# A change to a kernel

A Trainium2 kernel in Tile. Each change is traced through the code before it is run; then its result is given, and at the end why.

## The inputs

From the reference program:

~~~python
D_MODEL = 1024
BATCH = 1
SEQ = 1024
DEPTH = 1
D_MIX = D_MODEL
HG_HEADS = 4
HG_DK = 128
HG_DV = 128
HG_WIDTH = HG_HEADS * HG_DV
HG_CHUNK = 64
SG_GROUPS = 4
SG_CH = 128
SG_WIDTH = SG_GROUPS * SG_CH
SG_CHUNK = 128
IN_COLS = 3 * HG_HEADS * HG_DK + HG_WIDTH + 2 * SG_WIDTH
SPLIT_POINTS = (HG_HEADS * HG_DK, 2 * HG_HEADS * HG_DK, 2 * HG_HEADS * HG_DK + HG_WIDTH,
                2 * HG_HEADS * HG_DK + 2 * HG_WIDTH)
MOE_GROUPS = 4
MOE_EXPERTS_PER_GROUP = 8
MOE_EXPERTS = MOE_GROUPS * MOE_EXPERTS_PER_GROUP
MOE_TOP_K = 2
MOE_HIDDEN = 512
MOE_BLOCK = 128
ALPHA = (2.0 * DEPTH) ** 0.25
BETA = (8.0 * DEPTH) ** -0.25
LN_EPS = 1e-5
RMS_EPS = 1e-6
kernel_name = "hymba_hgrn2_gmlp_hiermoe_deepnorm_adaln"
_first_inputs = setup_inputs
_narrow_inputs = setup_inputs
~~~

The reference program's inputs, by name, type and shape:

~~~text
x: float32 [1, 1024, 1024]
c: float32 [1, 1024]
w_ada: float32 [1, 1024, 6144]
b_ada: float32 [1, 6144]
w_in: float32 [1, 1024, 3072]
lb_logits: float32 [2, 512]
hg_norm_w: float32 [1, 128]
sg_ln_g: float32 [1, 512]
sg_ln_b: float32 [1, 512]
sg_w: float32 [1, 4, 128, 128]
sg_b: float32 [1, 4, 128]
w_out: float32 [1, 1024, 1024]
ln1_g: float32 [1, 1024]
ln1_b: float32 [1, 1024]
router_group_w: float32 [1, 1024, 4]
router_group_b: float32 [1, 4]
router_expert_w: float32 [1, 4, 1024, 8]
router_expert_b: float32 [1, 4, 8]
w_up: float32 [1, 32, 1024, 1024]
w_down: float32 [1, 32, 512, 1024]
ln2_g: float32 [1, 1024]
ln2_b: float32 [1, 1024]
~~~

## The kernel

This version passes the check below.

~~~python
from collections import deque
from contextlib import ExitStack
import concourse.bass as bass
import concourse.tile as tile
from concourse import mybir
from concourse.bass import ds
from concourse._compat import with_exitstack
F32 = mybir.dt.float32
F32R = mybir.dt.float32r
BF16 = mybir.dt.bfloat16
I32 = mybir.dt.int32
U32 = mybir.dt.uint32
U8 = mybir.dt.uint8
AF = mybir.ActivationFunctionType
OP = mybir.AluOpType
AX = mybir.AxisListType
PSUM = bass.MemoryType.PSUM
ALPHA = 2.0 ** 0.25
LN_EPS = 1e-5
RMS_EPS = 1e-6
P = 128
T = 1024
D = 1024
NH = 4
HALF = 512
NE = 32
RING = 26
NS = 6
LEAD = 3
COLS = [slice(0, 512), slice(512, 1024)]
@with_exitstack
def tile_hybrid_moe_layer(
    ctx: ExitStack, tc: tile.TileContext,
    x: bass.AP, c: bass.AP, w_ada: bass.AP, b_ada: bass.AP, w_in: bass.AP, lb_logits: bass.AP,
    hg_norm_w: bass.AP, sg_ln_g: bass.AP, sg_ln_b: bass.AP, sg_w: bass.AP, sg_b: bass.AP,
    w_out: bass.AP, ln1_g: bass.AP, ln1_b: bass.AP, rg_w: bass.AP, rg_b: bass.AP,
    re_w: bass.AP, re_b: bass.AP, w_up: bass.AP, w_down: bass.AP, ln2_g: bass.AP, ln2_b: bass.AP,
    out: bass.AP,
):
    nc = tc.nc
    V, S, G, PE = nc.vector, nc.scalar, nc.gpsimd, nc.tensor
    dram = ctx.enter_context(tc.tile_pool(name="dram", bufs=1, space=bass.MemoryType.DRAM))
    const = ctx.enter_context(tc.tile_pool(name="const", bufs=1))
    keep = ctx.enter_context(tc.tile_pool(name="keep", bufs=1))
    y0a, y0b, y1a, uu_, vn_ = (keep.tile([P, 2048], F32, name=n) for n in ("y0a", "y0b", "y1a", "uu", "vn"))
    mixer = ExitStack()
    p1 = mixer.enter_context(tc.tile_pool(name="p1", bufs=1, reuse_waits="tile"))
    proj = ExitStack()
    p2 = proj.enter_context(tc.tile_pool(name="p2", bufs=1, reuse_waits="tile"))
    ps = proj.enter_context(tc.tile_pool(name="ps", bufs=4, space=PSUM, reuse_waits="tile"))
    ctx.enter_context(tc.manual_schedule())
    pools = [ps]
    def acc():
        return pools[0].tile([P, 512], F32, name="acc")
    def sm(shape=(P, 512)):
        return pools[0].tile(list(shape), F32, name="sm")
    def cst(shape, dt, name):
        return const.tile(shape, dt, name=name)
    def halves(t):
        return [t[:, 0:1024], t[:, 1024:2048]]
    def row_bcast(ap, n):
        return bass.AP(tensor=ap.tensor, offset=ap.offset, ap=[[0, P], [1, n]])
    def load(dst, src):
        nc.sync.dma_start(dst, src)
    QP, KS, Fg, TL, Vv_, gs_ = (p1.tile([P, 2048], F32, name=n) for n in ("QP", "KS", "Fg", "TL", "Vv", "gs"))
    vec = [p1.tile([P, 1024], F32, name=f"vec{i}") for i in range(5)]
    wct = p1.tile([P, NH, P], F32, name="wct")
    sgc = p1.tile([P, NH, P], F32, name="sgc")
    g2p = cst([P, 1024], F32, "g2p")
    xf = x[0]
    wada, win, wout = w_ada[0], w_in[0], w_out[0]
    wup, wdown = w_up[0], w_down[0]
    h2d = dram.tile([T, D], F32, name="h2d")
    xad = dram.tile([T, D], F32, name="xad")
    yd = dram.tile([2 * T, D], F32, name="yd")
    small = uu_[0:40, 1536:1664]
    load(small[0:8], c[0].rearrange("(k p) -> k p", p=P))
    load(small[8:24], b_ada[0, 0:2048].rearrange("(g p) -> g p", p=P))
    load(small[24:32], lb_logits.rearrange("r (h p) -> (r h) p", p=P))
    load(small[32:36], sg_ln_g[0].rearrange("(g p) -> g p", p=P))
    load(small[36:40], sg_ln_b[0].rearrange("(g p) -> g p", p=P))
    xstage = [vec[0:4], halves(Fg) + halves(y0b)]
    adav = wada.rearrange("(k p) n -> p k n", p=P)
    def x_tile(half, k):
        return xstage[half][k // 2].rearrange("p (j i n) -> p j i n", j=2, i=4)[:, k % 2]
    def x_load(half, k):
        load(x_tile(half, k), xf[half * HALF:(half + 1) * HALF, k * P:(k + 1) * P].rearrange("(i p) n -> p i n", p=P))
    def ada1_tile(j):
        return (TL, Vv_, gs_, KS)[j % 4].rearrange("p (k a n) -> p k a n", k=8, a=2)
    def ada1_load(j):
        for a in range(2):
            load(ada1_tile(j)[:, :, a], adav[:, :, a * 1024 + j * P:a * 1024 + (j + 1) * P])
    wraw = [p2.tile([P, 2, 512], F32, name=f"wr{k}") for k in range(3)]
    Ab = [p2.tile([P, 4, P], F32, name=f"Ab{i}") for i in range(4)]
    KT = p2.tile([P, 4, P], F32, name="KT")
    St = [p2.tile([P, 4, P], F32, name=f"St{i}") for i in range(2)]
    sq = p2.tile([P, 4, P], F32, name="sq")
    ya = p2.tile([P, 4, P], F32, name="ya")
    gnw = p2.tile([P, P], F32, name="gnw")
    whi = [p2.tile([P, 2, 512], F32R, name=f"whi{k}") for k in range(2)]
    wlo = [p2.tile([P, 2, 512], F32R, name=f"wlo{k}") for k in range(2)]
    hTh = [p2.tile([P, 512], F32R, name=f"hTh{k}") for k in range(8)]
    hTl = [p2.tile([P, 512], F32R, name=f"hTl{k}") for k in range(8)]
    units = [(half, b, kc) for half in range(2) for b in (0, 1, 2, 3, 5, 4) for kc in range(4)]
    def w_load(u):
        if u < len(units):
            half, b, kc = units[u]
            load(wraw[u % 3], win[kc * 256:(kc + 1) * 256, b * 512:(b + 1) * 512].rearrange("(j p) n -> p j n", p=P))
    def w_split(u):
        if u < len(units):
            S.activation(whi[u % 2], wraw[u % 3], AF.Copy)
            (G if u % 3 == 2 or u < 3 else V).tensor_tensor(wlo[u % 2], wraw[u % 3], whi[u % 2], op=OP.subtract)
    for j in range(4):
        ada1_load(j)
        x_load(0, j)
        if j % 2:
            w_load(j // 2)
    jp = uu_[:, 0:P].bitcast(I32)
    G.iota(jp, pattern=[[1, P]], base=0, channel_multiplier=-1)
    ident = cst([P, P], F32, "ident")
    V.tensor_scalar(ident, jp, 0.0, None, op0=OP.is_equal)
    ones = cst([P, P], F32, "ones")
    V.memset(ones, 1.0)
    ptr = sm((P, 40))
    PE.transpose(ptr, small, ident[0:40, 0:40])
    sv = cst([P, 40], F32, "sv")
    V.tensor_copy(sv, ptr)
    cact = cst([P, 8], F32, "cact")
    S.activation(cact, sv[:, 0:8], AF.Silu)
    bias1 = sv[:, 8:24].rearrange("p (a k) -> p a k", a=2)
    V.tensor_scalar(bias1[:, 1], bias1[:, 1], 1.0, None, op0=OP.add)
    lng, lnb = sv[:, 32:36], sv[:, 36:40]
    ss = cst([P, 2, 8], F32, "ss")
    sh1, sc1 = ss[:, 0], ss[:, 1]
    def ada1_sum(j):
        w = ada1_tile(j)
        ac = y1a[:, 1024 * (j % 2):1024 * (j % 2) + 512].rearrange("p (c n) -> p c n", c=2)
        for k in range(8):
            wk = w[:, k].rearrange("p a n -> p (a n)")
            if k < 2:
                V.tensor_scalar(ac[:, k], wk, cact[:, k:k + 1], None, op0=OP.mult)
            else:
                V.scalar_tensor_tensor(ac[:, k % 2], wk, cact[:, k:k + 1], ac[:, k % 2], op0=OP.mult, op1=OP.add)
        return ac
    def ada1_turn(ac):
        p = sm((P, 2))
        for a in range(2):
            for k in range(2):
                PE.matmul(p[:, a:a + 1], ac[:, k, a * P:(a + 1) * P], ones[:, 0:1], start=k == 0, stop=k == 1)
        return p
    def h_turn(half, k):
        p = sm()
        for i in range(4):
            PE.transpose(p[:, i * P:(i + 1) * P], x_tile(half, k)[:, i], ident)
        return p
    htmp = [vec[4][:, sl] for sl in COLS]
    def h_hi(k, p):
        S.activation(hTh[k], p, AF.Identity, bias=sh1[:, k:k + 1], scale=sc1[:, k:k + 1])
        S.activation(htmp[k % 2], p, AF.Identity, bias=sh1[:, k:k + 1], scale=sc1[:, k:k + 1])
    def h_lo(k):
        V.tensor_tensor(hTl[k], htmp[k % 2], hTh[k], op=OP.subtract)
    def h_split(k, p):
        h_hi(k, p)
        h_lo(k)
    Vv, gs, vn, uu = (t.rearrange("p (c n) -> p c n", c=4) for t in (Vv_, gs_, vn_, uu_))
    yA = [y0a.rearrange("p (k t) -> p k t", k=4), y1a.rearrange("p (k t) -> p k t", k=4)]
    yB = [y0b.rearrange("p (k t) -> p k t", k=4), uu]
    t128 = cst([P, 16], F32, "t128")
    rms = cst([P, 8, 4], F32, "rms")
    lb = cst([P, 4], F32, "lb")
    oml = cst([P, 4], F32, "oml")
    masks = [cst([P, 64], U8, f"mask{lv}") for lv in range(7)]
    def chd(t):
        return t.rearrange("p (c h t) -> p c h t", c=4, h=4)
    def tl(lv, pair):
        if lv == 0:
            t, o, n = Fg, 0, 2048
        elif lv < 7:
            t, o, n = TL, 2048 - (4096 >> lv), 2048 >> lv
        else:
            t, o, n = t128, 0, 16
        return t[:, o + pair * (n // 2):o + (pair + 1) * (n // 2)]
    def diag(c4):
        p = sm((P, 4, P))
        for hd in range(4):
            PE.matmul(p[:, hd], chd(KS)[:, c4, hd], chd(QP)[:, c4, hd], start=True, stop=True)
        V.tensor_tensor(Ab[c4], p, ident[:, None, :].to_broadcast([P, 4, P]), op=OP.mult)
        if c4 % 2:
            sl = slice((c4 // 2) * 1024, (c4 // 2 + 1) * 1024)
            V.tensor_tensor(QP[:, sl], QP[:, sl], Fg[:, sl], op=OP.mult)
    def level(lv, c4):
        h = 1 << lv
        nb = 64 // h
        p = sm((P, 4, nb, h))
        for hd in range(4):
            PE.matmul(p[:, hd], chd(KS)[:, c4, hd],
                      chd(QP)[:, c4, hd].rearrange("p (b two i) -> p b two i", two=2, i=h)[:, :, 1, :],
                      start=True, stop=True)
        V.copy_predicated(Ab[c4].rearrange("p d (b two i) -> p d b two i", two=2, i=h)[:, :, :, 1, :],
                          masks[lv].rearrange("p (b i) -> p b i", i=h)[:, None].to_broadcast([P, 4, nb, h]), p)
        if c4 % 2:
            pr = c4 // 2
            sl = slice(pr * 1024, (pr + 1) * 1024)
            tv = tl(lv, pr).rearrange("p (b two) -> p b two", two=2)
            n2 = 512 >> lv
            qv = QP[:, sl].rearrange("p (b two i) -> p b two i", two=2, i=h)[:, :, 1, :]
            kv = KS[:, sl].rearrange("p (b two i) -> p b two i", two=2, i=h)[:, :, 0, :]
            V.tensor_tensor(qv, qv, tv[:, :, 0:1].to_broadcast([P, n2, h]), op=OP.mult)
            V.tensor_tensor(kv, kv, tv[:, :, 1:2].to_broadcast([P, n2, h]), op=OP.mult)
            V.tensor_tensor(tl(lv + 1, pr), tv[:, :, 0], tv[:, :, 1], op=OP.mult)
    def hgrn_items():
        items = [lambda c4=c4: diag(c4) for c4 in range(4)]
        for lv in range(7):
            items += [lambda lv=lv, c4=c4: level(lv, c4) for c4 in range(4)]
        return items
    def rooted(f):
        roots.add(f)
        return f
    roots = set()
    def out_items(half):
        def turn_k(c4):
            pk = sm((P, 4, P))
            for hd in range(4):
                PE.transpose(pk[:, hd], chd(KS)[:, c4, hd], ident)
            S.activation(KT, pk, AF.Copy)
        def mix(c4):
            cg = half * 4 + c4
            p = sm((P, 4, P))
            for hd in range(4):
                PE.matmul(p[:, hd], Ab[c4][:, hd], Vv[:, c4, hd * P:(hd + 1) * P], start=True, stop=cg == 0)
                if cg > 0:
                    PE.matmul(p[:, hd], chd(QP)[:, c4, hd], St[cg % 2][:, hd], start=False, stop=True)
            r = rms[:, cg]
            S.activation(ya, p, AF.Copy)
            S.activation(sq, p, AF.Square)
            V.tensor_reduce(r, sq, axis=AX.X, op=OP.add)
            V.tensor_scalar(r, r, 1.0 / P, RMS_EPS, op0=OP.mult, op1=OP.add)
            S.activation(r, r, AF.Sqrt)
        def state(c4):
            cg = half * 4 + c4
            pn = sm((P, 4, P))
            for hd in range(4):
                PE.matmul(pn[:, hd], KT[:, hd], Vv[:, c4, hd * P:(hd + 1) * P], start=True, stop=True)
            sn = St[(cg + 1) % 2]
            if cg == 0:
                V.tensor_copy(sn, pn)
            else:
                for hd in range(4):
                    V.scalar_tensor_tensor(sn[:, hd], St[cg % 2][:, hd], t128[:, c4 * 4 + hd:c4 * 4 + hd + 1],
                                           pn[:, hd], op0=OP.mult, op1=OP.add)
        def scale(c4):
            r = rms[:, half * 4 + c4]
            V.reciprocal(r, r)
            V.tensor_tensor(ya, ya, r[:, :, None].to_broadcast([P, 4, P]), op=OP.mult)
            V.tensor_tensor(ya, ya, gs[:, c4].rearrange("p (h v) -> p h v", h=4), op=OP.mult)
        def turn_y(c4):
            pt = sm((P, 4, P))
            for hd in range(4):
                PE.transpose(pt[:, hd], ya[:, hd], ident)
            S.activation(yA[half][:, :, c4 * P:(c4 + 1) * P], pt, AF.Copy)
        last = half == 1
        items = []
        for c4 in range(5):
            if c4:
                items.append(lambda c4=c4: scale(c4 - 1))
            if c4 < 4 and not (last and c4 == 3):
                items.append(lambda c4=c4: turn_k(c4))
            else:
                items.append(lambda: None)
            if c4:
                items.append(lambda c4=c4: turn_y(c4 - 1))
            if c4 < 4:
                items.append(rooted(lambda c4=c4: mix(c4)))
                if not (last and c4 == 3):
                    items.append(lambda c4=c4: state(c4))
                else:
                    items.append(lambda: None)
        return items
    vst = cst([P, 4, 6], F32, "vst")
    vmv = cst([P, 4, 2], F32, "vmv")
    def gmlp_norms():
        def stats():
            for i in range(4):
                V.bn_aggr(vmv[:, i], vst[:, i])
            sd = vmv[:, :, 1]
            V.tensor_scalar(sd, sd, LN_EPS, None, op0=OP.add)
            S.activation(sd, sd, AF.Sqrt)
        def norm():
            sd = vmv[:, :, 1]
            V.reciprocal(sd, sd)
            for i in range(4):
                V.tensor_scalar(vn[:, i], vn[:, i], vmv[:, i, 0:1], vmv[:, i, 1:2], op0=OP.subtract, op1=OP.mult)
        return [rooted(stats), norm]
    def gmlp_mixes(half):
        def mix(c4):
            p = sm((P, 4, P))
            for g in range(4):
                PE.matmul(p[:, g], vn[:, c4, g * P:(g + 1) * P], wct[:, g], start=True, stop=True)
            t = gs[:, c4 % 2].rearrange("p (h t) -> p h t", h=4)
            for g in range(4):
                V.scalar_tensor_tensor(t[:, g], p[:, g], lng[:, g:g + 1], sgc[:, g], op0=OP.mult, op1=OP.add)
            sl = slice(c4 * P, (c4 + 1) * P)
            G.tensor_tensor(yB[half][:, :, sl], t, uu[:, :, sl], op=OP.mult)
        return [lambda c4=c4: mix(c4) for c4 in range(4)]
    def ada2_load(i):
        k, j = divmod(i, 4)
        load(halves(y1a)[i % 2], wada[k * P:(k + 1) * P, 2048 + j * 1024:3072 + j * 1024])
    def ada2_step(i):
        k, j = divmod(i, 4)
        w = halves(y1a)[i % 2]
        if i < 4:
            S.activation(vec[j], w, AF.Copy, scale=cact[:, k:k + 1])
        elif j:
            S.activation(w, w, AF.Copy, scale=cact[:, k:k + 1])
            G.tensor_tensor(vec[j], vec[j], w, op=OP.add)
        else:
            V.scalar_tensor_tensor(vec[j], w, cact[:, k:k + 1], vec[j], op0=OP.mult, op1=OP.add)
        if i + 2 < 32:
            ada2_load(i + 2)
    def ada2_row(j):
        return halves(uu_)[j % 2][0:1, :]
    def ada2_row_load(j):
        load(ada2_row(j), b_ada[0:1, 2048 + j * 1024:3072 + j * 1024])
    def ada2_row_add(j):
        G.tensor_tensor(vec[j][0:1, :], vec[j][0:1, :], ada2_row(j), op=OP.add)
    g1p, vB, vA, vab, vag = vec
    def ada2_items():
        st = {}
        def bc(j):
            r = []
            for sl in COLS:
                p = sm()
                PE.matmul(p, ones, vec[j][:, sl], start=True, stop=True)
                r.append((p, sl))
            return r
        def a():
            load(vag, row_bcast(ln1_g, 1024))
            for p, sl in bc(3):
                S.activation(g2p[:, sl], p, AF.Identity, bias=1.0)
            load(vab, row_bcast(ln1_b, 1024))
        def b():
            for p, sl in bc(0):
                S.activation(g1p[:, sl], p, AF.Identity, bias=1.0)
        def c_():
            t = halves(y1a)[0]
            for p, sl in bc(2):
                V.scalar_tensor_tensor(t[:, sl], p, 1.0, vab[:, sl], op0=OP.add, op1=OP.mult)
                V.scalar_tensor_tensor(vA[:, sl], p, 1.0, vag[:, sl], op0=OP.add, op1=OP.mult)
        def d():
            t = halves(y1a)[0]
            for p, sl in bc(1):
                V.tensor_tensor(vB[:, sl], p, t[:, sl], op=OP.add)
            S.activation(vag, vag, AF.Copy, scale=ALPHA)
            S.activation(vab, vab, AF.Copy, scale=ALPHA)
        return [a, b, lambda: None, c_, d]
    before = cst([P, P], BF16, "before")
    ones_b = cst([P, P], BF16, "ones_b")
    iota = cst([P, 256], F32, "iota")
    pv = cst([P, 1], F32, "pv")
    aid1 = cst([P, 8, 2], F32, "aid1")
    sent = cst([P, 1], F32, "sent")
    thr = cst([P, 7], F32, "thr")
    gcol = cst([P, NE], F32, "gcol")
    rw = cst([P, 8, 40], F32, "rw")
    rb = cst([1, 40], F32, "rb")
    le = cst([P, 2, 4], F32, "le")
    lm = cst([P, 4], F32, "lm")
    def const_lb():
        l0, l1 = sv[:, 24:28], sv[:, 28:32]
        V.tensor_tensor(lm, l0, l1, op=OP.max)
        V.tensor_tensor(le[:, 0], l0, lm, op=OP.subtract)
        V.tensor_tensor(le[:, 1], l1, lm, op=OP.subtract)
        S.activation(le, le, AF.Exp)
        V.tensor_tensor(lm, le[:, 0], le[:, 1], op=OP.add)
        V.reciprocal(lm, lm)
        V.tensor_tensor(lb, le[:, 0], lm, op=OP.mult)
        V.tensor_scalar(oml, lb, -1.0, 1.0, op0=OP.mult, op1=OP.add)
    def const_iotas():
        si = uu_[:, 256:320].bitcast(I32)
        G.iota(si, pattern=[[0, 64]], base=0, channel_multiplier=1)
        for lv in range(7):
            h = 1 << lv
            ti = uu_[:, 320 + 64 * lv:384 + 64 * lv].bitcast(I32)
            G.iota(ti, pattern=[[2 * h, 64 // h], [1, h]], base=h, channel_multiplier=0)
        imp = dict(allow_small_or_imprecise_dtypes=True)
        G.iota(iota, pattern=[[1, 256]], base=0, channel_multiplier=0, **imp)
        G.iota(pv, pattern=[[1, 1]], base=0, channel_multiplier=1, **imp)
        G.iota(aid1, pattern=[[256, 8], [1, 2]], base=1, channel_multiplier=2, **imp)
        G.iota(thr, pattern=[[128, 7]], base=128, channel_multiplier=0, **imp)
        G.iota(gcol, pattern=[[1, 4], [0, 8]], base=0, channel_multiplier=0, **imp)
        G.memset(ones_b, 1.0)
        G.memset(rw[:, :, 4:8], 0.0)
        G.memset(rb, -3.0e38)
    def const_masks():
        si = uu_[:, 256:320].bitcast(I32)
        for lv in range(7):
            ti = uu_[:, 320 + 64 * lv:384 + 64 * lv].bitcast(I32)
            V.tensor_tensor(ti, ti, si, op=OP.bitwise_xor)
        for lv in range(7):
            ti = uu_[:, 320 + 64 * lv:384 + 64 * lv].bitcast(I32)
            V.tensor_single_scalar(ti, ti, lv, op=OP.logical_shift_right)
        for lv in range(7):
            ti = uu_[:, 320 + 64 * lv:384 + 64 * lv].bitcast(I32)
            V.tensor_scalar(masks[lv], ti, 1.0, None, op0=OP.is_equal)
    def const_router():
        V.tensor_scalar(sent, pv, 2.0, 4096.0, op0=OP.mult, op1=OP.add)
        V.tensor_scalar(before, jp, 0.0, None, op0=OP.is_gt)
        load(rw[:, :, 0:4], rg_w[0].rearrange("(k p) g -> p k g", p=P))
        for g in range(4):
            load(rw[:, :, 8 + 8 * g:16 + 8 * g], re_w[0, g].rearrange("(k p) e -> p k e", p=P))
        load(rb[:, 0:4], rg_b)
        load(rb[:, 8:40], re_b.rearrange("o g e -> o (g e)"))
    sgraw = uu_[:, 1024:1536].rearrange("p (g s) -> p g s", g=NH)
    def const_gmlp_load():
        load(gnw, row_bcast(hg_norm_w, P))
        load(sgraw, sg_w[0].rearrange("g t s -> t g s"))
        load(sgc.rearrange("p g t -> p (g t)"), row_bcast(sg_b, 512))
    def const_gmlp():
        upto = uu_[:, 128:256]
        V.tensor_scalar(upto, jp, 0.0, None, op0=OP.is_ge)
        pw = sm((P, NH, P))
        for g in range(NH):
            PE.transpose(pw[:, g], sgraw[:, g, :], ident)
        V.tensor_tensor(wct, pw, upto[:, None, :].to_broadcast([P, NH, P]), op=OP.mult)
    def const_gmlp2():
        pr = sm((P, NH, P))
        PE.matmul(pr, ones, wct, start=True, stop=True)
        for g in range(NH):
            V.scalar_tensor_tensor(sgc[:, g], pr[:, g], lnb[:, g:g + 1], sgc[:, g], op0=OP.mult, op1=OP.add)
    wo_raw = halves(Fg) + halves(TL)
    def wo_load(k):
        load(wo_raw[k % 4], wout[k * P:(k + 1) * P, :])
    bg = deque()
    ada2 = [None]
    def run_bg():
        if bg:
            bg.popleft()()
    def unit_mm(u, a, after, part=range(4)):
        half, b, kc = units[u]
        hi, lo = whi[u % 2], wlo[u % 2]
        for i in part:
            sl = slice(i * P, (i + 1) * P)
            for j in range(2):
                k = 2 * kc + j
                st, sp = k == 0, k == 7
                if b in (0, 1, 4):
                    PE.matmul(a[i], hi[:, j, sl], hTh[k], start=st, stop=False)
                    PE.matmul(a[i], hi[:, j, sl], hTl[k], start=False, stop=False)
                    PE.matmul(a[i], lo[:, j, sl], hTh[k], start=False, stop=sp)
                else:
                    PE.matmul(a[i], hTh[k][:, sl], hi[:, j], start=st, stop=False)
                    PE.matmul(a[i], hTh[k][:, sl], lo[:, j], start=False, stop=False)
                    PE.matmul(a[i], hTl[k][:, sl], hi[:, j], start=False, stop=sp)
            after(i)
    def evac(half, b, i, p):
        pc = p.rearrange("p (c t) -> p c t", c=4)
        if b == 0:
            S.activation(chd(QP)[:, :, i], pc, AF.Silu)
        elif b == 1:
            f, k = chd(Fg)[:, :, i], chd(KS)[:, :, i]
            S.activation(f, pc, AF.Sigmoid)
            V.tensor_scalar(f, f, oml[:, i:i + 1], lb[:, i:i + 1], op0=OP.mult, op1=OP.add)
            V.tensor_scalar(k, f, -1.0, 1.0, op0=OP.mult, op1=OP.add)
        elif b == 2:
            S.activation(Vv[:, i], p, AF.Copy)
        elif b == 3:
            S.activation(gs[:, i], p, AF.Silu)
            g3 = gs[:, i].rearrange("p (h v) -> p h v", h=4)
            G.tensor_tensor(g3, g3, gnw[:, None, :].to_broadcast([P, 4, P]), op=OP.mult)
        elif b == 5:
            S.activation(vn[:, i], p, AF.Gelu)
            V.bn_stats(vst[:, i], vn[:, i])
        else:
            S.activation(uu[:, i], p, AF.Gelu)
    const_iotas()
    a = [acc() for _ in range(4)]
    ac = ada1_sum(0)
    for k in range(8):
        pm = ada1_turn(ac)
        p = h_turn(0, k)
        if k + 4 < 8:
            ada1_load(k + 4)
            x_load(0, k + 4)
            if k % 2:
                w_load(2 + k // 2)
        if k < 7:
            ac = ada1_sum(k + 1)
        V.tensor_tensor(ss[:, :, k], pm, bias1[:, :, k], op=OP.add)
        h_hi(k, p)
        if k % 2 == 0:
            w_split(k // 2)
        if k:
            h_lo(k - 1)
        if k >= 2:
            unit_mm(k // 2 - 1, a, lambda i: None, range(2) if k % 2 == 0 else range(2, 4))
    h_lo(7)
    w_load(4)
    const_gmlp_load()
    ada2_load(0)
    ada2_load(1)
    w_load(5)
    w_load(6)
    def rate(u, i):
        if u < 8:
            return 0
        if u < 19:
            return i < 3
        return 1 + (i == 1)
    for u, (half, b, kc) in enumerate(units):
        if u < 3:
            continue
        if kc == 0:
            a = [acc() for _ in range(4)] if u > 3 else a
        if u > 3:
            w_load(u + 3)
        w_split(u + 1)
        if 4 <= u < 36:
            ada2_step(u - 4)
        if u in (11, 14):
            for j in ((0, 1) if u == 11 else (2, 3)):
                ada2_row_add(j)
        if u in (9, 11):
            for j in (u - 9, u - 8):
                ada2_row_load(j)
        if u == 36:
            bg.extendleft(reversed(ada2_items()))
        if half == 0 and b == 5:
            x_load(1, 2 * kc)
            x_load(1, 2 * kc + 1)
        if u == 3:
            const_lb()
            const_masks()
        if u == 5:
            const_gmlp()
            const_router()
        if u == 6:
            const_gmlp2()
        if u == 44:
            for k in range(4):
                wo_load(k)
        turn_next = half == 0 and b == 4
        def after(i):
            if kc == 3:
                evac(half, b, i, a[i])
            for _ in range(rate(u, i)):
                if bg and not (kc == 3 and bg[0] in roots):
                    bg.popleft()()
            if turn_next and kc and i in (0, 2):
                k = 2 * (kc - 1) + i // 2
                h_split(k, h_turn(1, k))
        if u == 27:
            while bg:
                run_bg()
        unit_mm(u, a, after)
        if turn_next and kc == 3:
            for k in (6, 7):
                h_split(k, h_turn(1, k))
        if kc == 3:
            if b == 1:
                bg.extend(hgrn_items())
            elif b == 3:
                bg.extend(out_items(half))
            elif b == 5:
                bg.extend(gmlp_norms())
            elif half == 0 and b == 4:
                bg.extend(gmlp_mixes(0))
        if False and kc == 3:
            print(u, len(bg))
    while bg:
        run_bg()
    ring = [h for t in (y0a, y0b, y1a, uu_, vn_) for h in halves(t)]
    RAW = {}
    SEQ0 = [(0, k) for k in range(8)] + [(1, 0), (1, 1)]
    def e_load(i):
        e, k = SEQ0[i]
        RAW[e, k] = t = ring[(i + 8) % 10]
        load(t, wup[e, k * P:(k + 1) * P, :])
    proj.close()
    outp = ExitStack()
    p3 = outp.enter_context(tc.tile_pool(name="p3", bufs=1, reuse_waits="tile"))
    wh, wl, yhb, ylb = [], [], [], []
    for k in range(8):
        wh.append(p3.tile([P, 1024], F32R, name=f"wh{k}"))
        wl.append(p3.tile([P, 1024], F32R, name=f"wl{k}"))
        if k < 2:
            yhb.append(p3.tile([P, 8, P], F32R, name=f"yh{k}"))
            ylb.append(p3.tile([P, 8, P], F32R, name=f"yl{k}"))
    Rt = p3.tile([P, 2, P], F32R, name="Rt")
    Ct = p3.tile([P, 2, 256], F32R, name="Ct")
    ps3 = outp.enter_context(tc.tile_pool(name="ps3", bufs=1, space=PSUM, reuse_waits="tile"))
    pa = [ps3.tile([P, 512], F32, name=f"pa{n}") for n in range(2)]
    pl = ps3.tile([P, 40], F32, name="pl")
    pr = ps3.tile([P, NE], F32, name="pr")
    ptab = ps3.tile([P, 256], F32, name="tab")
    def sm(shape=(P, 512)):
        return ps3.tile(list(shape), F32, name="sm", bufs=3)
    w12 = cst([P, 8, 2], F32, "w12")
    esum = cst([P, 2, NE], BF16, "esum")
    st1 = cst([P, 2, 2, 6], F32, "st1")
    mv1 = cst([P, 2, 2], F32, "mv1")
    gl8 = cst([P, 8, 4], F32, "gl8")
    gm8 = cst([P, 8, 8], F32, "gm8")
    em8 = cst([P, 8, 8], F32, "em8")
    G.memset(esum, 0.0)
    def sct(shape, dt, name):
        return const.tile(shape, dt, name=name, bufs=2)
    def xr(tt):
        return (halves(KS) + halves(gs_)[1:])[tt % 3]
    def xr_load(tt):
        load(xr(tt), xf[tt * P:(tt + 1) * P, :])
    def y_split(tt):
        half, c4 = divmod(tt, 4)
        yh, yl = yhb[tt % 2], ylb[tt % 2]
        for i, y in enumerate((yA[half], yB[half])):
            ysl = y[:, :, c4 * P:(c4 + 1) * P]
            S.activation(yh[:, 4 * i:4 * i + 4], ysl, AF.Copy)
            V.tensor_tensor(yl[:, 4 * i:4 * i + 4], ysl, yh[:, 4 * i:4 * i + 4], op=OP.subtract)
    def rt(tt):
        return halves(Fg)[tt % 2]
    def h2t(tt):
        return halves(TL)[tt % 2]
    h2T = [QP[:, 1024 * i:1024 * (i + 1)].rearrange("p (k t) -> p k t", k=8) for i in range(2)]
    def o_mm(tt, n, ks):
        yh, yl = yhb[tt % 2], ylb[tt % 2]
        sl = COLS[n]
        for k in ks:
            PE.matmul(pa[n], yh[:, k], wh[k][:, sl], start=k == 0, stop=False)
            PE.matmul(pa[n], yh[:, k], wl[k][:, sl], start=False, stop=False)
            PE.matmul(pa[n], yl[:, k], wh[k][:, sl], start=False, stop=k == 7)
    def o_sum(tt, n):
        r, sl = rt(tt), COLS[n]
        return [lambda: V.tensor_tensor(r[:, sl], pa[n], g1p[:, sl], op=OP.mult),
                lambda: V.scalar_tensor_tensor(r[:, sl], xr(tt)[:, sl], ALPHA, r[:, sl], op0=OP.mult, op1=OP.add),
                lambda: V.bn_stats(st1[:, tt % 2, n], r[:, sl])]
    def ln_a(b):
        V.bn_aggr(mv1[:, b], st1[:, b])
        sd = mv1[:, b, 1:2]
        V.tensor_scalar(sd, sd, LN_EPS, None, op0=OP.add)
        S.activation(sd, sd, AF.Sqrt)
    def ln_b(b):
        mu, sd = mv1[:, b, 0:1], mv1[:, b, 1:2]
        V.reciprocal(sd, sd)
        V.scalar_tensor_tensor(mu, mu, -1.0, sd, op0=OP.mult, op1=OP.mult)
        return mu, sd
    def o_norm(tt):
        r = rt(tt)
        nm, rs = ln_b(tt % 2)
        for sl in COLS:
            S.activation(r[:, sl], r[:, sl], AF.Identity, bias=nm, scale=rs)
    def o_mod(tt, n):
        r, h2, sl = rt(tt), h2t(tt), COLS[n]
        V.tensor_tensor(h2[:, sl], r[:, sl], vA[:, sl], op=OP.mult)
        (V if tt == 7 else G).tensor_tensor(h2[:, sl], h2[:, sl], vB[:, sl], op=OP.add)
    def o_keep(tt):
        xa = halves(Vv_)[tt % 2]
        G.tensor_tensor(xa, rt(tt), vag, op=OP.mult)
        G.tensor_tensor(xa, xa, vab, op=OP.add)
        G.dma_start(xad[tt * P:(tt + 1) * P, :], xa)
    def o_router(tt):
        h2 = h2t(tt)
        ht = h2T[tt % 2]
        PE.matmul(pl, ones[0:1, :], rb, start=True, stop=False)
        for n in range(2):
            p = sm((P, 4, P))
            for i in range(4):
                k = 4 * n + i
                PE.transpose(p[:, i], h2[:, k * P:(k + 1) * P], ident)
            S.activation(ht[:, 4 * n:4 * n + 4], p, AF.Copy)
        nc.scalar.dma_start(h2d[tt * P:(tt + 1) * P, :], h2)
    def o_logits(tt):
        ht = h2T[tt % 2]
        for k in range(8):
            PE.matmul(pl, ht[:, k], rw[:, k], start=False, stop=k == 7)
        S.activation(gl8[:, tt], pl[:, 0:4], AF.Copy)
    def route(tt):
        gi = sct([P, 8], U32, "gi")
        gf = sct([P, 1], F32, "gf")
        es = sct([P, NE], F32, "es")
        ei = sct([P, 8], U32, "ei")
        idf = sct([P, 2], F32, "idf")
        E = sct([P, 2, NE], BF16, "E")
        rk2 = sct([P, 2, NE], F32, "rk2")
        rk = sct([P, 2], F32, "rk")
        ge = sct([P, 2, 7], F32, "ge")
        bk = sct([P, 2], F32, "bk")
        pc2 = sct([P, 2, 2], F32, "pc2")
        gm, em = gm8[:, tt], em8[:, tt]
        def ranks():
            for kk in range(2):
                PE.matmul(pr, ones_b, esum[:, kk], start=kk == 0, stop=False)
            for kk in range(2):
                PE.matmul(pr, before, E[:, kk], start=False, stop=kk == 1)
        def rows():
            V.tensor_tensor(Rt, iota[:, None, 0:P].to_broadcast([P, 2, P]),
                            pc2[:, 0, :, None].to_broadcast([P, 2, P]), op=OP.is_equal)
        def cols(kk):
            V.tensor_scalar(Ct[:, kk], iota, pc2[:, 1, kk:kk + 1], aid1[:, tt, kk:kk + 1], op0=OP.is_equal, op1=OP.mult)
        def table():
            for kk in range(2):
                PE.matmul(ptab, Rt[:, kk], Ct[:, kk], start=(tt == 0 and kk == 0), stop=(tt == 7 and kk == 1),
                          skip_group_check=True)
        first = [
            lambda: V.max(gm, pl[:, 0:8]),
            lambda: V.max_index(gi, gm, pl[:, 0:8]),
            lambda: V.tensor_copy(gf, gi[:, 0:1]),
            lambda: V.tensor_scalar(es, gcol, gf, -3.0e38, op0=OP.not_equal, op1=OP.mult),
            lambda: V.tensor_tensor(es, es, pl[:, 8:40], op=OP.add),
            lambda: V.max(em, es),
            lambda: V.max_index(ei, em, es),
            lambda: V.tensor_copy(idf, ei[:, 0:2]),
            lambda: V.tensor_tensor(E, iota[:, None, 0:NE].to_broadcast([P, 2, NE]),
                                    idf[:, :, None].to_broadcast([P, 2, NE]), op=OP.is_equal)]
        second = [
            lambda: V.tensor_tensor(rk2, E, pr[:, None, :].to_broadcast([P, 2, NE]), op=OP.mult),
            lambda: V.tensor_reduce(rk, rk2, axis=AX.X, op=OP.add),
            lambda: V.tensor_tensor(ge, rk[:, :, None].to_broadcast([P, 2, 7]),
                                    thr[:, None, :].to_broadcast([P, 2, 7]), op=OP.is_ge),
            lambda: V.tensor_reduce(bk, ge, axis=AX.X, op=OP.add),
            lambda: V.scalar_tensor_tensor(pc2[:, 1], bk, 32.0, idf, op0=OP.mult, op1=OP.add),
            lambda: V.scalar_tensor_tensor(pc2[:, 0], bk, -128.0, rk, op0=OP.mult, op1=OP.add),
            rows, lambda: cols(0), lambda: cols(1),
            lambda: V.tensor_tensor(esum, esum, E, op=OP.add)]
        return first, ranks, second, table
    def weights():
        gx = sct([P, 8, 4], F32, "gx")
        pe = sct([P, 8, 2], F32, "pe")
        den = sct([P, 2, 8], F32, "den")
        V.tensor_tensor(gx, gl8, gm8[:, :, 0:1].to_broadcast([P, 8, 4]), op=OP.subtract)
        V.tensor_tensor(pe, em8[:, :, 0:2], em8[:, :, 0:1].to_broadcast([P, 8, 2]), op=OP.subtract)
        S.activation(gx, gx, AF.Exp)
        S.activation(pe, pe, AF.Exp)
        V.tensor_reduce(den[:, 0], gx, axis=AX.X, op=OP.add)
        V.tensor_reduce(den[:, 1], pe, axis=AX.X, op=OP.add)
        V.tensor_tensor(den[:, 0], den[:, 0], den[:, 1], op=OP.mult)
        V.reciprocal(den[:, 0], den[:, 0])
        V.tensor_tensor(w12, pe, den[:, 0, :, None].to_broadcast([P, 8, 2]), op=OP.mult)
    def run(ops, m=None):
        for _ in range(len(ops) if m is None else min(m, len(ops))):
            ops.pop(0)()
    xr_load(0)
    y_split(0)
    mixes = gmlp_mixes(1)
    def wo_split(k):
        S.activation(wh[k], wo_raw[k % 4], AF.Copy)
        (G if k in (3, 6) else V).tensor_tensor(wl[k], wo_raw[k % 4], wh[k], op=OP.subtract)
        if k + 4 < 8:
            wo_load(k + 4)
    wo_split(0)
    wo_split(1)
    run(mixes, 3)
    for k in range(8):
        if k + 2 < 8:
            wo_split(k + 2)
        for n in range(2):
            o_mm(0, n, [k])
        run(mixes)
    xr_load(1)
    y_split(1)
    run(o_sum(0, 0))
    todo = None
    for tt in range(1, 10):
        late = tt >= 8
        if tt < 8:
            o_mm(tt, 0, range(8))
            if tt + 1 < 8:
                xr_load(tt + 1)
        first, ranks, second, table = todo if todo else ([], lambda: None, [], lambda: None)
        if tt <= 8:
            run(o_sum(tt - 1, 1))
            ln_a((tt - 1) % 2)
            run(first, 5)
            o_norm(tt - 1)
            run(first)
            for n in range(2):
                o_mod(tt - 1, n)
        else:
            run(first)
        ranks()
        if tt == 8:
            o_router(7)
            o_logits(7)
        run(second)
        if late:
            table()
        if tt <= 8:
            o_keep(tt - 1)
        if tt < 8:
            run(o_sum(tt, 0))
            if tt + 1 < 8:
                y_split(tt + 1)
            o_mm(tt, 1, range(6))
            o_router(tt - 1)
            o_mm(tt, 1, [6])
            o_logits(tt - 1)
            o_mm(tt, 1, [7])
            table()
        todo = route(tt - 1) if tt <= 8 else None
        if tt == 2:
            e_load(0)
            e_load(1)
        if tt == 4:
            for i in range(2, 6):
                e_load(i)
        if tt == 6:
            for i in range(6, 10):
                e_load(i)
    aid = rw.rearrange("p k n -> p (k n)")[:, 0:256].bitcast(I32)
    z = gs_[:, 1664:1920]
    V.tensor_scalar(z, ptab, 0.0, sent, op0=OP.is_equal, op1=OP.mult)
    V.scalar_tensor_tensor(aid, ptab, -1.0, z, op0=OP.add, op1=OP.add)
    pc = sm((P, NE))
    for kk in range(2):
        PE.matmul(pc, ones_b, esum[:, kk], start=kk == 0, stop=kk == 1)
    nb = cst([P, NE], I32, "nb")
    nb2 = cst([P, NE], I32, "nb2")
    nbf = cst([P, NE], F32, "nbf")
    V.tensor_scalar(nbf, pc, 127.0, None, op0=OP.add)
    V.tensor_copy(nb, nbf)
    V.tensor_single_scalar(nb2, nb, 7, op=OP.logical_shift_right)
    outp.close()
    mixer.close()
    p4 = ctx.enter_context(tc.tile_pool(name="p4", bufs=1, reuse_waits="tile"))
    ps4 = ctx.enter_context(tc.tile_pool(name="ps4", bufs=1, space=PSUM, reuse_waits="tile"))
    xg = [p4.tile([P, 1024], F32, name=f"xg{i}") for i in range(3)]
    eyo = [p4.tile([P, 1024], F32, name=f"yo{i}") for i in range(2)]
    eact = p4.tile([P, 512], F32, name="act")
    exh = [p4.tile([P, 8, P], F32R, name=f"exh{i}") for i in range(2)]
    exl = [p4.tile([P, 8, P], F32R, name=f"exl{i}") for i in range(2)]
    ehi = [p4.tile([P, 1024], F32R, name=f"ehi{i}") for i in range(NS)]
    elo = [p4.tile([P, 1024], F32R, name=f"elo{i}") for i in range(NS)]
    ehh = p4.tile([P, 4, P], F32R, name="ehh")
    ehl = p4.tile([P, 4, P], F32R, name="ehl")
    ring += [p4.tile([P, 1024], F32, name=f"ring{i}") for i in range(10, RING)]
    tok = iota.bitcast(I32)
    pup = [[ps4.tile([P, 512], F32, name=f"up{i}{n}") for n in range(2)] for i in range(2)]
    pdn = [ps4.tile([P, 512], F32, name=f"dn{n}") for n in range(2)]
    def tp():
        return ps4.tile([P, 4, P], F32, name="tp", bufs=2)
    V.tensor_single_scalar(tok, aid, 1, op=OP.logical_shift_right)
    for t in xg:
        G.memset(t, 0.0)
    SEQ = [(0, 0), (0, 1)]
    for e in range(NE):
        SEQ += [(e, k) for k in range(2, 8)]
        SEQ += [(e + 1, k) for k in range(2)] if e + 1 < NE else []
        SEQ += [(e, k) for k in range(8, 12)]
    unused = deque(ring[10:])
    def eload(i, eng=None):
        if i < len(SEQ):
            e, k = SEQ[i]
            t = RAW[e, k] = unused.popleft()
            (eng or nc.sync).dma_start(t, wup[e, k * P:(k + 1) * P, :] if k < 8 else wdown[e, (k - 8) * P:(k - 7) * P, :])
    scat = []
    def split(e, k, j, eng):
        S.activation(ehi[j], RAW[e, k], AF.Copy)
        eng.tensor_tensor(elo[j], RAW[e, k], ehi[j], op=OP.subtract)
        return ehi[j], elo[j]
    def gather(t, tcol):
        G.indirect_dma_start(out=t, out_offset=None, in_=h2d,
                             in_offset=bass.IndirectOffsetOnAxis(ap=tcol, axis=0),
                             bounds_check=T - 1, oob_is_err=False)
    def turn(b, src):
        ps = []
        for n in range(2):
            p = tp()
            for j in range(4):
                k = 4 * n + j
                PE.transpose(p[:, j], src[:, k * P:(k + 1) * P], ident)
            ps.append(p)
        for n in range(2):
            sl = slice(4 * n, 4 * n + 4)
            S.activation(exh[b][:, sl], ps[n], AF.Copy)
            V.tensor_tensor(exl[b][:, sl], ps[n], exh[b][:, sl], op=OP.subtract)
    def mm(p, xh, xl, w, n, first, last):
        hi, lo = w
        sl = COLS[n]
        PE.matmul(p[n], xh, hi[:, sl], start=first, stop=False)
        PE.matmul(p[n], xh, lo[:, sl], start=False, stop=False)
        PE.matmul(p[n], xl, hi[:, sl], start=False, stop=last)
    def up(b, k, w):
        for n in range(2):
            mm(pup[b], exh[b][:, k], exl[b][:, k], w, n, k == 0, k == 7)
    def down(k, w):
        for n in range(2):
            mm(pdn, ehh[:, k], ehl[:, k], w, n, k == 0, k == 3)
    def up_end(b, w6, w7):
        for n in range(2):
            for k, w in ((6, w6), (7, w7)):
                mm(pup[b], exh[b][:, k], exl[b][:, k], w, n, False, k == 7)
    def hidden(b, parts=1):
        S.activation(eact, pup[b][0], AF.Silu)
        m = 512 // parts
        for q in range(parts):
            sl = slice(q * m, (q + 1) * m)
            V.tensor_tensor(eact[:, sl], pup[b][1][:, sl], eact[:, sl], op=OP.mult)
    def turn_hidden(parts=1):
        m = 4 // parts
        for q in range(parts):
            p = tp()
            sl = slice(q * m, (q + 1) * m)
            for j in range(q * m, (q + 1) * m):
                PE.transpose(p[:, j], eact[:, j * P:(j + 1) * P], ident)
            S.activation(ehh[:, sl], p[:, sl], AF.Copy)
            V.tensor_tensor(ehl[:, sl], p[:, sl], ehh[:, sl], op=OP.subtract)
    def finish(b, acol):
        yo = eyo[b]
        for n in range(2):
            V.tensor_tensor(yo[:, COLS[n]], pdn[n], g2p[:, COLS[n]], op=OP.mult)
        st = G.indirect_dma_start(out=yd, out_offset=bass.IndirectOffsetOnAxis(ap=acol, axis=0),
                                  in_=yo, in_offset=None, bounds_check=2 * T - 1, oob_is_err=False)
        for s in scat:
            tc.declare_no_dep(st.ins, s.ins, reason="each assignment has a row of its own")
        scat.append(st)
    def more(e, b, slots, tcol, acol):
        w = {}
        def sp(k):
            if k < 12:
                w[k] = split(e, k, slots[k % len(slots)], V)
        ld = len(slots) - 1
        sp(0)
        turn(b, xg[2])
        for k in range(1, ld):
            sp(k)
        for k in range(8):
            sp(k + ld)
            up(b, k, w[k])
        hidden(b, 2)
        turn_hidden(2)
        for k in range(8, 12):
            sp(k + ld)
            down(k - 8, w[k])
        finish(b, acol)
    icol = [cst([P, 2], I32, f"icol{i}") for i in range(2)]
    gather(xg[0], tok[:, 0:1])
    gather(xg[1], tok[:, 1:2])
    for i in range(10, RING - 6):
        eload(i)
    W = {}
    def dg(tt, kk):
        return xg[kk][:, tt * P:(tt + 1) * P]
    def ahead(i):
        if i < len(SEQ):
            e, k = SEQ[i]
            W[i] = split(e, k, i % NS, G if k % 3 == 1 else V)
    def early(e):
        n = nc.values_load(nb2[0:1, e:e + 1], engines=[mybir.EngineType.Pool], min_val=0, max_val=8,
                           skip_runtime_bounds_check_because="1024 tokens give at most 8 blocks")
        with tc.If(n > 1):
            gather(xg[2], tok[:, NE + e:NE + e + 1])
    for i in range(LEAD):
        ahead(i)
    for i in range(RING - 6, RING):
        eload(i, nc.scalar)
    turn(0, xg[0])
    loaded = RING
    pos = 0
    for i, (e, k) in enumerate(SEQ):
        if k == 2:
            early(e)
        ahead(i + LEAD)
        if k < 6:
            up(e % 2, k, W[i])
        elif k < 8:
            if k == 7:
                up_end(e % 2, W[i - 1], W[i])
        else:
            down(k - 8, W[i])
        if k == 4 and e + 1 < NE:
            turn((e + 1) % 2, xg[(e + 1) % 2])
            if e + 2 < NE:
                gather(xg[e % 2], tok[:, e + 2:e + 3])
        if (e, k) == (1, 4):
            weights()
        if e == NE - 1 and 2 <= k < 10:
            for kk in range(2):
                V.tensor_scalar(dg(k - 2, kk), ident, w12[:, k - 2, kk:kk + 1], None, op0=OP.mult)
        if k == 7:
            hidden(e % 2)
            if e + 1 == NE:
                turn_hidden()
        if k == 0 and e:
            turn_hidden()
        if k == 11:
            b = e % 2
            finish(b, aid[:, e:e + 1])
            n = nc.values_load(nb2[0:1, e:e + 1], min_val=0, max_val=8,
                               skip_runtime_bounds_check_because="1024 tokens give at most 8 blocks")
            slots = [(i + 1 + LEAD + q) % NS for q in range(NS - LEAD)]
            with tc.If(n > 1):
                more(e, b, slots, None, aid[:, NE + e:NE + e + 1])
                with tc.If(n > 2):
                    with tc.For_i(2, n, 1) as j:
                        ic = icol[b]
                        V.tensor_copy(ic[:, 0:1], tok[:, ds(j * NE + e, 1)])
                        V.tensor_copy(ic[:, 1:2], aid[:, ds(j * NE + e, 1)])
                        gather(xg[2], ic[:, 0:1])
                        more(e, b, slots, None, ic[:, 1:2])
            unused.extend(RAW.pop((e, k)) for k in range(12))
            while unused and loaded < len(SEQ):
                eload(loaded)
                loaded += 1
            if e == NE - 2:
                l2g, l2b, *rt = [unused.popleft() for _ in range(10)]
                for tt in range(8):
                    nc.sync.dma_start(rt[tt], xad[tt * P:(tt + 1) * P, :])
                nc.sync.dma_start(l2g, row_bcast(ln2_g, 1024))
                nc.sync.dma_start(l2b, row_bcast(ln2_b, 1024))
    yv = yd.rearrange("(t k) n -> t k n", k=2)
    yt = list(unused)
    for tt in range(8):
        for kk in range(2):
            nc.sync.dma_start(yt[2 * tt + kk], yv[tt * P:(tt + 1) * P, kk])
    pt = [pup[0], pup[1], pdn]
    def t_sum(tt):
        p, r = pt[tt % 3], rt[tt]
        for n, sl in enumerate(COLS):
            for kk in range(2):
                PE.matmul(p[n], dg(tt, kk), yt[2 * tt + kk][:, sl], start=kk == 0, stop=kk == 1 and tt % 2 == 1)
            if tt % 2 == 0:
                PE.matmul(p[n], ident, r[:, sl], start=False, stop=True)
    def t_stat(tt):
        p, r = pt[tt % 3], rt[tt]
        for n, sl in enumerate(COLS):
            if tt % 2:
                V.tensor_tensor(r[:, sl], p[n], r[:, sl], op=OP.add)
                V.bn_stats(st1[:, tt % 2, n], r[:, sl])
            else:
                V.bn_stats(st1[:, tt % 2, n], p[n])
        ln_a(tt % 2)
    def t_norm(tt):
        p, r = pt[tt % 3], rt[tt]
        nm, rs = ln_b(tt % 2)
        for n, sl in enumerate(COLS):
            S.activation(r[:, sl], r[:, sl] if tt % 2 else p[n], AF.Identity, bias=nm, scale=rs)
            (V if tt == 7 else G).tensor_tensor(r[:, sl], r[:, sl], l2g[:, sl], op=OP.mult)
    def t_out(tt):
        r = rt[tt]
        for sl in COLS:
            V.tensor_tensor(r[:, sl], r[:, sl], l2b[:, sl], op=OP.add)
        nc.sync.dma_start(out[0, tt * P:(tt + 1) * P, :], r)
    for tt in range(10):
        if tt < 8:
            t_sum(tt)
        if 1 <= tt <= 8:
            t_stat(tt - 1)
            t_norm(tt - 1)
        if tt >= 2:
            t_out(tt - 2)
_INS = ['x', 'c', 'w_ada', 'b_ada', 'w_in', 'lb_logits', 'hg_norm_w', 'sg_ln_g', 'sg_ln_b', 'sg_w', 'sg_b',
        'w_out', 'ln1_g', 'ln1_b', 'router_group_w', 'router_group_b', 'router_expert_w', 'router_expert_b',
        'w_up', 'w_down', 'ln2_g', 'ln2_b']
def kernel(**inputs):
    import numpy as np
    import concourse.bacc as bacc
    from concourse.bass_utils import run_bass_kernel_spmd
    nc = bacc.Bacc("TRN2", target_bir_lowering=False, num_devices=1)
    arrays, args = {}, []
    for name in _INS:
        a = np.ascontiguousarray(inputs[name])
        arrays[f"in_{name}"] = a
        args.append(nc.dram_tensor(f"in_{name}", a.shape, mybir.dt.from_np(a.dtype), kind="ExternalInput").ap())
    o = nc.dram_tensor("out_0", (1, T, D), F32, kind="ExternalOutput").ap()
    with tile.TileContext(nc) as tc:
        tile_hybrid_moe_layer(tc, *args, o)
    r = run_bass_kernel_spmd(nc, [arrays], core_ids=[0])
    return r.results[0]["out_0"]
~~~

## The check

Each version is built for the chip and then run in the instruction-level simulator with its race detector on. The run must end, and the outputs must be finite and agree with the reference within bounds. A version can fail by a data race, a semaphore race, a deadlock, NaN or inf, wrong values, a read of memory that it has not written, or a refusal by the build. The simulator fills memory that was never written with NaN and refuses most reads of bytes that still belong to an earlier tile. Tile gives a tile its slot at its first write; tiles of one tag take their slots in the order in which the code first writes them, while other ready work may be reordered; a deadlock over slots is found when the kernel is built.

## Change 1, to the kernel above

~~~diff
--- before.py
+++ after.py
@@ -75,10 +75,10 @@
     yd = dram.tile([2 * T, D], F32, name="yd")
     small = uu_[0:40, 1536:1664]
     load(small[0:8], c[0].rearrange("(k p) -> k p", p=P))
-    load(small[8:24], b_ada[0, 0:2048].rearrange("(g p) -> g p", p=P))
-    load(small[24:32], lb_logits.rearrange("r (h p) -> (r h) p", p=P))
-    load(small[32:36], sg_ln_g[0].rearrange("(g p) -> g p", p=P))
-    load(small[36:40], sg_ln_b[0].rearrange("(g p) -> g p", p=P))
+    nc.scalar.dma_start(small[8:24], b_ada[0, 0:2048].rearrange("(g p) -> g p", p=P))
+    nc.scalar.dma_start(small[24:32], lb_logits.rearrange("r (h p) -> (r h) p", p=P))
+    nc.scalar.dma_start(small[32:36], sg_ln_g[0].rearrange("(g p) -> g p", p=P))
+    nc.scalar.dma_start(small[36:40], sg_ln_b[0].rearrange("(g p) -> g p", p=P))
     xstage = [vec[0:4], halves(Fg) + halves(y0b)]
     adav = wada.rearrange("(k p) n -> p k n", p=P)
     def x_tile(half, k):
@@ -109,7 +109,7 @@
     def w_split(u):
         if u < len(units):
             S.activation(whi[u % 2], wraw[u % 3], AF.Copy)
-            (G if u % 3 == 2 or u < 3 else V).tensor_tensor(wlo[u % 2], wraw[u % 3], whi[u % 2], op=OP.subtract)
+            (G if u % 3 == 2 or u < 4 else V).tensor_tensor(wlo[u % 2], wraw[u % 3], whi[u % 2], op=OP.subtract)
     for j in range(4):
         ada1_load(j)
         x_load(0, j)
@@ -474,24 +474,28 @@
             S.activation(uu[:, i], p, AF.Gelu)
     const_iotas()
     a = [acc() for _ in range(4)]
-    ac = ada1_sum(0)
+    def h_begin(k):
+        ac = ada1_sum(k)
+        return ada1_turn(ac), h_turn(0, k)
+    nxt = h_begin(0)
     for k in range(8):
-        pm = ada1_turn(ac)
-        p = h_turn(0, k)
+        pm, p = nxt
         if k + 4 < 8:
             ada1_load(k + 4)
             x_load(0, k + 4)
             if k % 2:
                 w_load(2 + k // 2)
+        if k % 2 == 0:
+            w_split(k // 2)
+        if 2 <= k < 6:
+            unit_mm(k // 2 - 1, a, lambda i: None, range(2) if k % 2 == 0 else range(2, 4))
         if k < 7:
-            ac = ada1_sum(k + 1)
+            nxt = h_begin(k + 1)
         V.tensor_tensor(ss[:, :, k], pm, bias1[:, :, k], op=OP.add)
         h_hi(k, p)
-        if k % 2 == 0:
-            w_split(k // 2)
         if k:
             h_lo(k - 1)
-        if k >= 2:
+        if k >= 6:
             unit_mm(k // 2 - 1, a, lambda i: None, range(2) if k % 2 == 0 else range(2, 4))
     h_lo(7)
     w_load(4)
~~~

### Trace

1. The diff, hunk by hunk.
 - Loads of `small[8:24]`, `[24:32]`, `[32:36]` and `[36:40]` move from `nc.sync` to `nc.scalar`. Region: `uu_[0:40, 1536:1664]`.
 - `w_split`: condition `u < 3` becomes `u < 4`. Only u=3 changes engine, for `wlo[1]`.
 - `h_begin(k)` bundles `ada1_sum(k)`, `ada1_turn` and `h_turn(0, k)`. It touches `y1a`, the `sm` tag and `x_tile`.
 - In the loop, `w_split(k // 2)` moves up to follow the loads.
 - For k in 2..5, `unit_mm` moves above `h_begin(k+1)`, the `ss` add, `h_hi(k)` and `h_lo(k-1)`. For k=6,7 it stays last.

2. The scalar queue loads. Rows 8..39 are written by four DMAs and rows 0..7 by the sync one. The reader is `PE.transpose(ptr, small, ident[0:40, 0:40])`, later in program order. The DMA page of the Trainium skill gives the ACT queue plain hardware-generated copies, and says that queues do not order data, only completion semaphores do. Tile tracks each writer of `uu_` and emits those waits. The row ranges are disjoint, and start partitions 8, 24, 32 and 36 are DMA destinations, not engine operands. `const_iotas` writes columns 256..767 of `uu_`, `jp` uses 0..127, and `small` uses 1536..1663, so nothing overlaps. Closed.

3. `w_split(3)` on G. Operands: `wraw[0]` and `whi[1]` in, `wlo[1]` out, all in SBUF. G already does this same subtraction with F32R output for u=0,1,2, and no PSUM is involved. `wraw[0]` holds unit 3, loaded by `w_load(3)` at k=3 (2 + 3//2 = 3). `w_split(0)` read the old contents at k=0. The op is legal and its data is present.

4. Do the `sm` slots suffice? `ps` has bufs=4, with tags `acc` and `sm`, each tile one bank: 8 banks. In order: `ptr` in slot 0, pm0 in 1, p0 in 2. At k=0 `h_begin(1)` takes pm1 in 3 and p1 in 0. `ptr` was read by `V.tensor_copy(sv, ptr)` before that. At k=1 pm2 takes slot 1, whose reader, the `ss` add of k=0, is already issued; p2 takes slot 2, read by `h_hi(0)`, issued too. Middle trip k=3: `h_begin(4)` needs the slots of pm2 and p2, with readers issued at k=2. Last, k=6: `h_begin(7)` needs pm5 and p5, read at k=5. Four live tiles at most, so no wait on a later reader.

5. Stage buffers of `h_begin`. `ada1_load(k + 4)` at k=0 overwrites `TL` (4 % 4 = 0). Its reader `ada1_sum(0)` was issued before the loop. At k=3, load 7 overwrites `KS`, read by `ada1_sum(3)` in `h_begin(3)` at k=2. The accumulator `ac` alternates halves of `y1a`: sum(2) reuses the half that turn(0) read earlier. `x_load(0, 4..7)` lands in `vec[2]` and `vec[3]`, fresh areas: k//2 selects the vec and k%2 the half. `h_begin(4)` at k=3 follows `x_load(0, 4)` at k=0. These hold.

6. Weight buffers after moving `w_split`. k=2: `w_split(1)` fills `whi[1]`. k=4: `w_split(2)` fills `whi[0]`; unit 0 read it at k=2 and k=3. k=6: `w_split(3)` fills `whi[1]`; unit 1 read it at k=4 and k=5. `w_split(2)` reads `wraw[2]`, loaded at k=1. Each split still precedes its unit's products, so the weight side is in order.

7. Does the moved `unit_mm` still find its activation operands? Unit 0 is (half 0, b=0, kc=0), so j=0,1 gives k=0,1 in the function. For b=0 the lines are
 `PE.matmul(a[i], hi[:, j, sl], hTh[k], ...)`,
 `PE.matmul(a[i], hi[:, j, sl], hTl[k], ...)`,
 `PE.matmul(a[i], lo[:, j, sl], hTh[k], ...)`.
 It needs `hTh[0]`, `hTl[0]`, `hTh[1]` and `hTl[1]`. Writers by trip:
 - trip 0: `h_hi(0)` writes `hTh[0]`; `if k:` skips `h_lo`.
 - trip 1: `h_hi(1)` writes `hTh[1]`; `h_lo(0)` writes `hTl[0]`.
 - trip 2: `w_split(1)`, then `unit_mm(0, a, ..., range(2))`, then `h_begin(3)`, the `ss` add, `h_hi(2)`, and only then `h_lo(1)`, which writes `hTl[1]`.
 So at trip 2, i=0, j=1, the matmul reads `hTl[1]` ahead of its first write.

8. Is there another writer of `hTl[1]`? The only other path is `h_split`, whose calls are guarded by `turn_next` (half 0, b=4), i.e. units 20..23, far later. The tile comes from `p2` with tag `hTl1`, and nothing else shares it. Before the change `h_lo(1)` stood above the product within the same trip, so the lag of one trip was exactly enough; the move removed it. Tile's dependency tracking cannot make a read wait for a write that comes after it in program order: the pair becomes write-after-read. The tile has not even received a slot at that read.

9. Other trips. k=3: `unit_mm(0, ..., range(2, 4))` follows `h_lo(1)` of trip 2, fine. k=4: unit 1 (kc=1) reads `hTl[3]`, written by `h_lo(3)` later in the same trip, so the same fault again. k=5 is fine. k=6: unit 2 reads `hTl[5]` after `h_lo(5)`, since that branch stayed last. k=7 likewise.

10. Could the read merely yield wrong numbers? `hTl[1]` has no earlier contents of its own. Never-written memory is NaN in the simulator, and the read precedes any write on every schedule, `manual_schedule` included, because the tracked order is the code's. The unwritten read therefore comes ahead of NaN showing in `a[0]`, and ahead of any comparison of values.

11. Weighing: queues, slots and weight buffers close. The read of `hTl[1]` at trip 2, repeated for `hTl[3]` at trip 4, is certain and is met first. The forecast is a failure as a read of memory that was never written, met when building or at that matmul.

Verdict before the run: it reads memory that it has not written, or goes out of bounds (chance of passing: 2 in 100).

### Result

The version read memory that it had not written, or went out of bounds.

~~~text
RuntimeError: Attempt to read data for sbuf tensor hTl1_127 (id: 51) accessed memory that's uninitialized
~~~

## Trying a fix

Steps 7 and 9 found this fault: the message's `hTl1_127` (id 51) is `hTl[1]`, read at trip 2, with `hTl[3]` following at trip 4. The repair puts `h_lo(k - 1)` ahead of the moved products, which stay above `h_begin(k + 1)`.

~~~diff
--- before.py
+++ after.py
@@ -488,4 +488,6 @@
         if k % 2 == 0:
             w_split(k // 2)
+        if k:
+            h_lo(k - 1)
         if 2 <= k < 6:
             unit_mm(k // 2 - 1, a, lambda i: None, range(2) if k % 2 == 0 else range(2, 4))
@@ -494,6 +496,4 @@
         V.tensor_tensor(ss[:, :, k], pm, bias1[:, :, k], op=OP.add)
         h_hi(k, p)
-        if k:
-            h_lo(k - 1)
         if k >= 6:
             unit_mm(k // 2 - 1, a, lambda i: None, range(2) if k % 2 == 0 else range(2, 4))
~~~

At trips 2 and 4 `hTl[1]` and `hTl[3]` are now written before the products. `h_lo(k - 1)` reads `htmp[(k - 1) % 2]`, filled by `h_hi(k - 1)` one trip earlier, and `h_hi(k + 1)` overwrites it only later. No tile, slot or PSUM bank is added, and the `sm` rotation keeps its order. A second fault hidden by the first remains possible, but the weights, loads and `y1a` halves recount in order, so a pass is likely. Chance of passing: 93 in 100.

The patched version passed the check.

The run confirms that `h_lo(k - 1)` ahead of the early products removes the refused read; the patched version was not run on a chip. It cures the fault and keeps every hunk of the change, the early products above `h_begin(k + 1)` included. It gives up having `ada1_sum(k + 1)` ahead of `h_lo(k - 1)` in VectorE's code order, in trips 1 to 6, though only in trips 2 and 4 does the early product need the earlier `h_lo(k - 1)`.

## Why change 1 failed

The rule comes from the message: here the matmul's SBUF read of bytes never written is refused. Tile's dependencies follow code order, so a later write cannot feed an earlier read. Before the change `h_lo(k - 1)` stood above the product in the same trip, which protected it.

A chip would be harmed too (not run): by the code, i = 0 and 1 at k=2 would multiply whatever SBUF holds at `hTl[1]` into `a[0]` and `a[1]`, which feed `QP`.

The trace in hindsight. The forecast before the first run was right. Step 7 decided it, by listing the writers trip by trip; step 8 ruled out another early writer, since `h_split` first runs in unit 21 (`turn_next and kc` excludes unit 20). The second fault, `hTl[3]` at k=4 in step 9, is real in the code but no run shows it, because the simulator stopped first; the patched version lacks it, as `h_lo(3)` there precedes unit 1's products. Step 11's doubt, building or the matmul, is narrowed: the message is a refused data read. The patched version keeps the scalar-queue loads, the engine change and `h_begin`, so its pass is in line with steps 2, 3, 5 and 6 in the simulator, though it tests none of them alone. It also runs step 4's case, since `pm` and `p` of one trip are still unread in code order when `h_begin` takes the next two `sm` tiles.

To carry over. When a software-pipelined loop moves a consumer above producers in the same trip, list for each consuming trip each operand's last writer, including the one that lags by a trip such as `h_lo(k - 1)`.
